# A change to a kernel

A Trainium2 kernel in Tile. Each change is traced through the code before it is run; then its result is given, and at the end why.

## The inputs

From the reference program:

~~~python
D_MODEL = 2048
BATCH = 1
SEQ = 256
DEPTH = 1
MIX_W = D_MODEL
DN_HEADS = 8
DN_HEAD_DIM = MIX_W // (2 * DN_HEADS)
DN_W = DN_HEADS * DN_HEAD_DIM
SB_HEADS = 8
SB_HEAD_DIM = MIX_W // (2 * SB_HEADS)
SB_W = SB_HEADS * SB_HEAD_DIM
CONV_K = 4
DN_CHUNK = 64
SB_BLOCK = 128
D_FF = ((8 * D_MODEL // 3 + 255) // 256) * 256
PLE_DIM = 256
RMS_EPS = 1e-6
L2_EPS = 1e-6
IN_SIZES = (DN_W, DN_W, DN_W, DN_W, DN_HEADS, DN_HEADS, SB_W, SB_W, SB_W)
IN_COLS = sum(IN_SIZES)
IN_SPLITS = tuple(int(s) for s in np.cumsum(IN_SIZES)[:-1])
kernel_name = "hybrid_deltanet_stickbreaking_macaron_block"
_drawn_inputs = setup_inputs
def setup_inputs(seed: int = 0) -> dict:
    key = jax.random.key(seed)
    ks = jax.random.split(key, 24)
    f32 = jnp.float32
    nrm = lambda k, shape, fan_in: jax.random.normal(k, shape, f32) * (fan_in ** -0.5)
    gain = lambda k, shape: 1.0 + 0.02 * jax.random.normal(k, shape, f32)
    dt = jnp.exp(jax.random.uniform(ks[20], (DEPTH, DN_HEADS), f32, np.log(1e-3), np.log(1e-1)))
    return {
        "x": jax.random.normal(ks[0], (BATCH, SEQ, D_MODEL), f32),
        "p": jax.random.normal(ks[1], (DEPTH, BATCH, SEQ, PLE_DIM), f32),
        "ffn1_norm": gain(ks[2], (DEPTH, D_MODEL)),
        "ffn1_w_gu": nrm(ks[3], (DEPTH, D_MODEL, 2 * D_FF), D_MODEL),
        "ffn1_w_down": nrm(ks[4], (DEPTH, D_FF, D_MODEL), D_FF),
        "mix_norm": gain(ks[5], (DEPTH, D_MODEL)),
        "w_in": nrm(ks[6], (DEPTH, D_MODEL, IN_COLS), D_MODEL),
        "dn_conv": nrm(ks[7], (DEPTH, CONV_K, 3 * DN_W), CONV_K),
        "dn_a_log": jnp.log(jax.random.uniform(ks[8], (DEPTH, DN_HEADS), f32, 1.0, 16.0)),
        "dn_dt_bias": dt + jnp.log(-jnp.expm1(-dt)),
        "dn_out_norm": gain(ks[9], (DEPTH, DN_HEAD_DIM)),
        "w_out": nrm(ks[10], (DEPTH, MIX_W, D_MODEL), MIX_W),
        "ffn2_norm": gain(ks[11], (DEPTH, D_MODEL)),
        "ffn2_w_gu": nrm(ks[12], (DEPTH, D_MODEL, 2 * D_FF), D_MODEL),
        "ffn2_w_down": nrm(ks[13], (DEPTH, D_FF, D_MODEL), D_FF),
        "ple_norm": gain(ks[14], (DEPTH, D_MODEL)),
        "ple_w_gate": nrm(ks[15], (DEPTH, D_MODEL, D_MODEL), D_MODEL),
        "ple_w_proj": nrm(ks[16], (DEPTH, PLE_DIM, D_MODEL), PLE_DIM),
        "final_norm": gain(ks[17], (D_MODEL,)),
    }
def setup_inputs(seed=0):
    import zlib
    import numpy as np
    out = dict(_drawn_inputs(seed))
    spreads = {}
    factors = {'ffn1_norm': 6.215,
     'mix_norm': 3.966,
     'dn_out_norm': 22.244,
     'ffn2_norm': 22.129,
     'ple_norm': 200.0,
     'final_norm': 22.538,
     'ple_w_gate': 30.872,
     'p': 8.0,
     'ple_w_proj': 8.0}
    for name, (base, spread) in spreads.items():
        noise = np.random.default_rng([zlib.crc32(name.encode()), seed]).standard_normal(out[name].shape)
        drawn = base * np.exp(spread * noise) if base else spread * noise
        out[name] = __import__('jax').numpy.asarray(drawn.astype(out[name].dtype))
    for name, factor in factors.items():
        out[name] = (out[name] * factor).astype(out[name].dtype)
    return out
~~~

## The kernel

This version passes the check below. Parts that the changes do not touch are left out, as marked.

~~~python
from contextlib import ExitStack
import numpy as np
import concourse.bass as bass
import concourse.tile as tile
from concourse import mybir
from concourse._compat import with_exitstack
from concourse.masks import make_identity
F32 = mybir.dt.float32
F32R = mybir.dt.float32r
AF = mybir.ActivationFunctionType
ALU = mybir.AluOpType
AX = mybir.AxisListType
P = 128
T = 256
D = 2048
DFF = 5632
NB = 512
KD = D // P
KF = DFF // P
H = 8
LEAD = 2
PARTS = ((0, 3), (3, 7), (7, 11))
NS = 4
NS_DOWN = tuple(3 if i1 - i0 == 4 else 2 for i0, i1 in PARTS)
W_IN_ORDER = (2, 0, 4, 3, 1, 5, 8, 10, 12, 9, 11, 13, 6, 7)
NS_BEHIND = 2
NS_OUT = 2
PLAIN = {"1": 2, "2": 1}
EPS = 1e-6
QSCALE = P ** -0.5
@with_exitstack
def block_kernel(ctx, tc, a, out):
    nc = tc.nc
    PSUM = bass.MemoryType.PSUM
    cp = ctx.enter_context(tc.tile_pool(name="cp", bufs=1))
    wp = ctx.enter_context(tc.tile_pool(name="wp", bufs=1))
    act = ctx.enter_context(tc.tile_pool(name="act", bufs=1))
    sm = ctx.enter_context(tc.tile_pool(name="sm", bufs=1))
    ps = ctx.enter_context(tc.tile_pool(name="ps", bufs=1, space=PSUM))
    def mm_ps(name):
        return ps.tile([P, NB], F32, tag="mm", name=name, bufs=4)
    def mx_ps(name):
        return ps.tile([P, NB], F32, tag="mx", name=name, bufs=4)
    lanes = Lanes(4)
    dr = ctx.enter_context(tc.tile_pool(name="dr", bufs=1, space=bass.MemoryType.DRAM))
    def weight_pair(src, pool=wp, bufs=3, parts=1):
        raw = wp.tile([P, 2, NB], F32, tag="raw", name="raw", bufs=4)
        hi = pool.tile([P, 2, NB], F32R, tag="whi", name="whi", bufs=bufs)
        lo = pool.tile([P, 2, NB], F32R, tag="wlo", name="wlo", bufs=bufs)
        for i in range(parts):
            j = slice(2 * i // parts, 2 * (i + 1) // parts)
            nc.sync.dma_start(out=raw[:, j, :], in_=src[:, j, :])
        for i in range(parts):
            j = slice(2 * i // parts, 2 * (i + 1) // parts)
            nc.scalar.copy(hi[:, j, :], raw[:, j, :])
            nc.vector.tensor_tensor(out=lo[:, j, :], in0=raw[:, j, :], in1=hi[:, j, :], op=ALU.subtract)
        return hi, lo
    order, split, done = [], [], [0, 0]
    def next_weights():
# ... lines 60 to 72 left out
        return split.pop(0)[1]
    def accumulate(outs, xs, nk):
        for g in range(nk // 2):
            whi, wlo = next_weights()
# ... lines 77 to 85 left out
            lanes.step()
    def products(ps_t, t, xs, ws, n):
        for g, (whi, wlo) in enumerate(ws):
            for j in range(2):
                k = 2 * g + j
                xh, xl = xs(k)
                c = slice(t * P, (t + 1) * P)
                nc.tensor.matmul(ps_t, xh[:, c], whi[:, j, n], start=k == 0, stop=False)
                nc.tensor.matmul(ps_t, xh[:, c], wlo[:, j, n], start=False, stop=False)
                nc.tensor.matmul(ps_t, xl[:, c], whi[:, j, n], start=False, stop=k == 2 * len(ws) - 1)
    zero = act.tile([P, NB], F32, tag="junk", name="zero", bufs=1)
    nc.vector.memset(zero[:, 0:P], 0.0)
    idle = mx_ps("idle")
    for _ in range(10):
        nc.tensor.matmul(idle[:, 0:P], zero[:, 0:P], zero[:, 0:P], start=True, stop=True)
    fill = sm.tile([P, 64], F32, tag="fill", name="fill")
    nc.gpsimd.memset(fill, 0.0)
    gains = cp.tile([P, 4, KD], F32, tag="gains", name="gains")
    nc.scalar.dma_start(out=gains, in_=a["gains"])
    h = act.tile([P, 2, D], F32, tag="h", name="h")
    ident = cp.tile([P, P], F32, tag="ident", name="ident")
    make_identity(nc, ident)
    mhalf = cp.tile([P, 2 * H], F32, tag="mhalf", name="mhalf")
    nc.vector.memset(mhalf, -0.5)
    warm = cp.tile([P, 16], F32, tag="warm", name="warm")
    nc.scalar.copy(warm, mhalf)
    def new_nT():
        hi = [act.tile([P, 4, T], F32R, tag="nTh", name="nTh", bufs=4) for _ in range(4)]
        lo = [act.tile([P, 4, T], F32R, tag="nTl", name="nTl", bufs=4) for _ in range(4)]
        return hi, lo
    def picker(hi, lo):
        return lambda k: (hi[k // 4][:, k % 4, :], lo[k // 4][:, k % 4, :])
    def split_scaled(hi, lo, src, gain):
        nc.scalar.activation(hi, src, AF.Copy, scale=gain)
        nc.vector.scalar_tensor_tensor(out=lo, in0=src, scalar=gain, in1=hi.bitcast(F32),
                                       op0=ALU.mult, op1=ALU.subtract)
    def transposed(src, dst=None):
        scr = dr.tile([P, 2, 4, P], F32, tag="scr", name="scr", bufs=2)
        tmp = [act.tile([P, 4, P], F32, tag="nat", name="tb", bufs=4) for _ in range(2)]
# ... lines 125 to 131 left out
        if dst is None:
            dst = [act.tile([P, 4, P], F32, tag="nat", name="tT", bufs=4) for _ in range(2)]
# ... lines 134 to 142 left out
        return dst
    def norm_block_behind(nT, which, j, tmp):
        hi, lo = nT
        yield
        tT = tmp()
        yield from transposed(lambda t: h[:, t, block(j)], tT)
        for kk in range(4):
            split_scaled(*(n[j][:, kk, :].rearrange("p (t q y) -> p (t q) y", t=2, q=4) for n in (hi, lo)),
                         tT[:, :, :, 32 * kk:32 * kk + 32].rearrange("p t q y -> p (t q) y"),
                         gains[:, which, 4 * j + kk:4 * j + kk + 1])
            if kk == 1:
                yield
    def norm_block(nT, which, j, tmp, new=mx_ps):
        if j < 3:
            lanes.add(0, norm_block_behind(nT, which, j, tmp))
            return
        hi, lo = nT
        for kk in range(2):
            tr = new("tr_n")
            for q in range(2):
                k = 4 * j + 2 * kk + q
                for t in range(2):
                    nc.tensor.transpose(tr[:, q * T + t * P:q * T + (t + 1) * P],
                                        h[:, t, k * P:(k + 1) * P], ident)
            for q in range(2):
                k = 4 * j + 2 * kk + q
                split_scaled(hi[j][:, 2 * kk + q, :], lo[j][:, 2 * kk + q, :],
                             tr[:, q * T:(q + 1) * T], gains[:, which, k:k + 1])
    def sumsq(stat, t, c, col):
        n = c.stop - c.start
        junk = act.tile([P, NB], F32, tag="junk", name="junk", bufs=1)
        nc.scalar.activation(junk[:, 0:n], h[:, t, c], AF.Square, accum_out=stat[:, t, col:col + 1])
    def block(j):
        return slice(j * NB, (j + 1) * NB)
    def new_stat():
        st = sm.tile([P, 2, 5], F32, tag="stat", name="stat", bufs=2)
        nc.vector.memset(st, 0.0)
        return st
    def rstd(stat, t=None):
        st, n = (stat, 2) if t is None else (stat[:, t:t + 1, :], 1)
        r = sm.tile([P, n], F32, tag="rstd", name="rstd", bufs=2)
        nc.vector.tensor_reduce(out=r, in_=st, axis=AX.X, op=ALU.add)
        nc.vector.tensor_scalar(out=r, in0=r, scalar1=1.0 / D, scalar2=EPS, op0=ALU.mult, op1=ALU.add)
        r2 = sm.tile([P, n], F32, tag="rstd2", name="rstd2", bufs=2)
        nc.gpsimd.tensor_tensor(out=r2, in0=r, in1=mhalf[:, 0:n], op=ALU.pow)
        return r2
    current, sides = [None], {}
    class Group:
        def __init__(self, kind, part, src, quarters, ns, bank, nb=0):
            self.kind, self.part, self.src, self.ns, self.nb, self.bank = kind, part, src, ns, nb, bank
            self.quarters, self.raw, self.first = quarters, {}, False
            self.last = part == len(PARTS) - 1
            self.banks = self.follower = None
            self.plain = [(b, g) for b in range(2) for g in range(ns, len(src[0]))]
            if kind == "dn" and nb == 0:
                self.plain.sort(key=lambda x: x[1] >= len(src[0]) - 2)
            elif kind == "behind":
                self.plain.sort(key=lambda x: x[1] // 2)
            self.sums = self.all_sums()
        def new_banks(self):
            new = mx_ps if self.bank else mm_ps
            self.banks = [new(x) for x in (("d0", "d1") * 2 if self.kind == "dn" else ("g0", "g1", "u0", "u1"))]
        def load(self, j, b):
            self.raw[j, b] = raw = current[0].tile([P, NS, NB], F32, tag=self.home[j, b], name="R")[:, 0:self.ns]
            self.queue.dma_start(out=raw, in_=self.quarters[b][j])
        def loads(self, last=None):
            free = [last.home[q] for q in ((0, 1), (1, 0), (1, 1), (0, 0))] if last else ["R0", "R1", "R2", "R3"]
            self.queue = nc.gpsimd if last else nc.sync
            use = (0, 0), (0, 1), (1, 1), (1, 0)
            self.home = dict(zip(use, free))
            return [("load", lambda q=q: self.load(*q)) for q in use]
        def all_sums(self):
            fp = current[0]
            def halved(j, b):
                w = self.raw[j, b]
                hi = fp.tile([P, NS, NB], F32R, tag="shi", name="shi", bufs=2)[:, 0:self.ns]
                lo = fp.tile([P, NS, NB], F32R, tag="slo", name="slo", bufs=2)[:, 0:self.ns]
                keep(nc.scalar.copy(hi, w))
                nc.vector.tensor_tensor(out=lo, in0=w, in1=hi, op=ALU.subtract)
                return hi, lo
            def keep(ins):
                return tc.keep_in_program_order(ins) if self.first == "2" else ins
            def add(x, y):
                keep(nc.vector.tensor_tensor(out=self.raw[x], in0=self.raw[x], in1=self.raw[y], op=ALU.add))
            def add_loaded(x, y):
                if self.first:
                    return add(x, y)
                nc.gpsimd.dma_start(out=self.raw[x], in_=self.quarters[y[1]][y[0]], accum_op=ALU.add)
            for i, q in enumerate(((0, 0), (0, 0), (0, 0), (0, 1), (1, 0), (1, 1), (0, 0))):
                ws = halved(*q)
                if i == 0:
                    add((0, 0), (0, 1))
                    add_loaded((0, 1), (1, 1))
                elif i == 1:
                    add((0, 0), (1, 1))
                elif i == 2:
                    add_loaded((0, 0), (1, 0))
                yield ws
        def product(self, i):
# ... lines 242 to 252 left out
            def add(out, x, op):
                part = act.tile([P, NB], F32, tag="nat", name="part", bufs=4)
                nc.scalar.copy(part, x)
                nc.vector.tensor_tensor(out=out, in0=out, in1=part, op=op)
# ... lines 257 to 259 left out
            elif i == 3:
                add(c21, c22, ALU.subtract)
                add(c22, c12, ALU.add)
    def sources(name, blk):
        q, pairs = a[name + "q"][blk], a[name][blk]
        return [q[:, :, g, :].rearrange("j p n -> p j n") for g in range(q.shape[2])] + \
            [pairs[g] for g in range(pairs.shape[0])], q
    def plain(group, b, g, xs):
        whi, wlo = next_weights()
        for j in range(2):
            k = 2 * g + j
            xh, xl = xs(k)
            st, sp = not group.ns and k == 0, k == 2 * len(group.src[b]) - 1
            for t in range(2):
                c = slice(t * P, (t + 1) * P)
                o = group.banks[2 * b + t]
                nc.tensor.matmul(o, xh[:, c], whi[:, j, :], start=st, stop=False, skip_group_check=True)
                nc.tensor.matmul(o, xh[:, c], wlo[:, j, :], start=False, stop=False, skip_group_check=True)
                nc.tensor.matmul(o, xl[:, c], whi[:, j, :], start=False, stop=sp, skip_group_check=True)
        lanes.step()
    def plan(n):
        groups = []
        for p, (i0, i1) in enumerate(PARTS):
            for i in range(i0, i1):
                plain = PLAIN[n]
                if i < plain:
                    src = [([a[f"w_gu{n}0"][2 * i + b][g] for g in range(KD // 2)], None) for b in range(2)]
                else:
                    src = [sources("w_gu" + n, 2 * (i - plain) + b) for b in range(2)]
                groups.append(Group("gu", p, [x[0] for x in src], [x[1] for x in src], NS if i >= plain else 0,
                                    len(groups) % 2))
            for nb in (0, 2):
                src = [sources(f"w_down{n}{p}", nb + b) for b in range(2)]
                groups.append(Group("dn", p, [x[0] for x in src], [x[1] for x in src], NS_DOWN[p], len(groups) % 2, nb))
        if n == "2":
            src = [sources("w_behind", b) for b in range(2)]
            groups.append(Group("behind", len(PARTS), [x[0] for x in src], [x[1] for x in src], NS_BEHIND,
                                len(groups) % 2))
        if n == "1":
            groups[0].plain.sort(key=lambda x: x[1])
        made, carried = [], []
        for i, group in enumerate(groups):
            group.follower = follower = groups[i + 1] if i + 1 < len(groups) else None
            after = groups[i + 2] if i + 2 < len(groups) else None
            n_plain = len(group.plain)
            at, loads, carried = [], {0: carried}, []
            if follower is not None and follower.ns:
                first = 8 if not group.ns else 4 if follower.kind == "behind" else \
                    1 if group.kind == follower.kind else 2
                at = [min(first + j, n_plain - 1) for j in range(7)]
                if not group.ns:
                    follower.first = n
                    loads.setdefault(max(at[0] - 5, 0), []).extend(follower.loads())
                if after is not None and after.ns:
                    *three, last = after.loads(follower)
                    for x, one in zip((4, 5, 6), three):
                        loads.setdefault(at[x], []).append(one)
                    carried = [last]
            todo = []
            for j, (b, g) in enumerate(group.plain):
                todo.append(("plain", (b, g)))
                order.append(("pair", group.src[b][g]))
                if group.kind == "behind" and g == KD // 2 - 1:
                    order.append(("pair", a["w_pp"][b]))
                for x in range(7):
                    if at and at[x] == j:
                        todo.append(("seventh", x))
                        order.append(("sum", follower))
                order.extend(loads.get(j, []))
            made.append((group, todo))
        return made
    def plan_out():
        src = [[a["w_out0"][b][g] for g in range(KD // 2)] for b in range(2)]
        one = Group("wo", 0, src, [None] * 2, 0, 0)
        src = [sources("w_out", b) for b in range(2)]
        two = Group("wo", 0, [x[0] for x in src], [x[1] for x in src], NS_OUT, 1, 2)
        one.follower, two.first = two, "wo"
        made = []
        for group in (one, two):
            todo = []
            for j, (b, g) in enumerate(group.plain):
                todo.append(("plain", (b, g)))
                order.append(("pair", group.src[b][g]))
                if group is one and 8 <= j < 15:
                    todo.append(("seventh", j - 8))
                    order.append(("sum", two))
                if group is one and j == 3:
                    order.extend(two.loads())
            made.append((group, todo))
        return made
    ffn_plan = {"1": plan("1")}
    order += [("pair", a["w_in"][blk][g]) for blk in W_IN_ORDER for g in range(KD // 2)]
    out_plan = plan_out()
    ffn_plan["2"] = plan("2")
    order += [("pair", a["w_pg"][2][g]) for g in range(KD // 2)] + [("pair", a["w_pp"][2])]
    order.append(("pair", a["w_pp"][3]))
    def halves(kind, his, los, ns, wait=0):
        for _ in range(wait):
            yield
        fp = current[0]
        sh = fp.tile([P, NS, 2, 2, P], F32R, tag="Sh", name="Sh")
        sl = fp.tile([P, NS, 2, 2, P], F32R, tag="Sl", name="Sl")
        def side(i, g):
            if i in (0, 4, 6):
                k, t = 2 * (g % 2) + (i > 0), i // 6
                c = slice(t * P, (t + 1) * P)
                return his[g // 2][:, k, c], los[g // 2][:, k, c]
            j, t = {1: (1, 1), 2: (0, 0), 3: (0, 1), 5: (1, 0)}[i]
            return sh[:, g, j, t, :], sl[:, g, j, t, :]
        sides[kind] = side
        for g0 in range(0, ns, 2):
# ... lines 371 to 376 left out
            if n == 2:
                x = fp.tile([P, 2 * NB], F32, tag="sil", name="S")
            else:
                x = act.tile([P, NB], F32, tag="nat", name="S", bufs=4)
# ... lines 381 to 391 left out
    def ffn(n, nT, r, scale, next_norm, stat):
        xs = picker(*nT)
        late = callable(r)
        with tc.tile_pool(name="ffn", bufs=1) as fp:
            hTh, hTl = [], []
            def down_input(u, sil, th, tl, last):
# ... lines 398 to 402 left out
                tb = fp.tile([P, 4, 2, P], F32, tag="tT", name="tb")
# ... lines 404 to 408 left out
                scr = dr.tile([P, 4, 2, P], F32, tag="scr2", name="scr2", bufs=2)
# ... lines 410 to 412 left out
                tT = fp.tile([P, 4, 2, P], F32, tag="tT", name="tT")
# ... lines 414 to 423 left out
            def gated(g):
                sil = fp.tile([P, 2, NB], F32, tag="sil", name="sil")
                for t in range(2):
                    nc.scalar.activation(sil[:, t, :], g[t], AF.Silu, scale=r[:, t:t + 1])
                return sil
# ... lines 429 to 431 left out
            for group, todo in ffn_plan[n]:
# ... lines 433 to 446 left out
                for kind, one in todo:
# ... lines 448 to 450 left out
                    b, g = one
                    plain(group, b, g, (lambda k: picker(hTh, hTl)(4 * i0 + k)) if dn else xs)
                    if g < len(group.src[b]) - 1:
                        continue
                    outs = group.banks[2 * b:2 * b + 2]
                    if dn:
                        nb = group.nb + b
                        for t in range(2):
# ... lines 459 to 461 left out
                            if group.last:
                                sumsq(stat, t, block(nb), nb)
                        if group.last:
                            norm_block(nxt, next_norm, nb, lambda: fp.tile([P, 2, 4, P], F32, tag="tT", name="tT"),
                                       mm_ps if group.follower or n == "2" else mx_ps)
                            lanes.advance(0)
                    elif b == 0:
                        if not late:
                            sil = gated(outs)
                    else:
                        if late:
                            r = r()
                            sil = gated(group.banks[0:2])
                            late = False
                        th = fp.tile([P, 4, T], F32R, tag="hTh", name="hTh", bufs=max(i1 - i0 for i0, i1 in PARTS))
                        tl = fp.tile([P, 4, T], F32R, tag="hTl", name="hTl", bufs=max(i1 - i0 for i0, i1 in PARTS))
                        hTh.append(th)
                        hTl.append(tl)
                        i0, i1 = PARTS[group.part]
                        last = (3 if i1 - i0 == 4 else 2) if len(hTh) == i1 else 0
                        gen = down_input(outs, sil, th, tl, last)
# ... lines 483 to 488 left out
    nT = new_nT()
    def load_x(k0):
        xp = act.tile([P, 2, T], F32, tag="nat", name="xT", bufs=4)
        if k0 == 0:
            nc.sync.dma_start(out=xp[:, 0, :], in_=a["xT"][:, 0, :])
            nc.scalar.dma_start(out=xp[:, 1, :], in_=a["xT"][:, 1, :])
        else:
            nc.sync.dma_start(out=xp, in_=a["xT"][:, k0:k0 + 2, :])
        for k in (k0, k0 + 1):
            split_scaled(nT[0][k // 4][:, k % 4, :], nT[1][k // 4][:, k % 4, :], xp[:, k - k0, :],
                         gains[:, 0, k:k + 1])
    stat = new_stat()
    r_first = []
    def first_loads():
        todo = [(t, j) for t in range(2) for j in range(4)]
        xs_at = {2 * k - 1 if k < 4 else k + 3: 2 * k for k in range(1, KD // 2)}
        for i in range(1, 16):
# ... lines 506 to 510 left out
            if 7 <= i < 15:
                t, j = todo[i - 7]
                sumsq(stat, t, block(j), j)
            yield
        r_first.append(rstd(stat))
    load_x(0)
    lanes.add(0, first_loads())
    def r1():
        lanes.drain()
        return r_first[0]
    stat2 = new_stat()
    nT = ffn("1", nT, r1, 0.5, 1, stat2)
    stat = stat2
    r = rstd(stat)
    stat = new_stat()
    nT = mixer(tc, nc, a, act, mm_ps, mx_ps, accumulate, picker, new_nT, norm_block, sumsq, block, lanes, transposed,
               nT, r, h, stat, ident, mhalf, out_plan, plain, halves, current)
    r = rstd(stat)
    stat = new_stat()
    nT = ffn("2", nT, r, 0.5, 3, stat)
    r = rstd(stat)
    with tc.tile_pool(name="fin", bufs=1) as fp:
        fg = fp.tile([P, D], F32, tag="fg", name="fg")
        nc.scalar.dma_start(out=fg, in_=a["final_norm"].broadcast_to([P, D]))
        ph = fp.tile([P, 2, T], F32R, tag="ph", name="ph")
        pl = fp.tile([P, 2, T], F32R, tag="pl", name="pl")
        def split_p():
            pT = act.tile([P, 2, T], F32, tag="nat", name="pT", bufs=4)
            nc.sync.dma_start(out=pT, in_=a["pT"])
            for _ in range(3):
                yield
            nc.scalar.copy(ph, pT)
            nc.vector.tensor_tensor(out=pl, in0=pT, in1=ph, op=ALU.subtract)
        lanes.add(2, split_p())
        stat = new_stat()
        hf = fp.tile([P, 2, D], F32, tag="hf", name="hf")
        xs = picker(*nT)
        def gated(e, gt, c, t, col):
            n = c.stop - c.start
            s = act.tile([P, NB], F32, tag="nat", name="sg", bufs=4)[:, 0:n]
            nc.scalar.activation(s, gt, AF.Sigmoid, scale=r[:, t:t + 1])
            nc.vector.tensor_tensor(out=s, in0=e, in1=s, op=ALU.mult)
            nc.vector.tensor_tensor(out=h[:, t, c], in0=h[:, t, c], in1=s, op=ALU.add)
            sumsq(stat, t, c, col)
            nc.vector.tensor_tensor(out=hf[:, t, c], in0=h[:, t, c], in1=fg[:, c], op=ALU.mult)
        def embed(new):
            e = [new("e") for _ in range(2)]
            accumulate(e, lambda k: (ph[:, k, :], pl[:, k, :]), 2)
            return e
        group, todo = ffn_plan["2"][-1]
        for _, (nb, g) in todo:
# ... lines 562 to 588 left out
class Lanes:
    def __init__(self, n):
        self.q = [[] for _ in range(n)]
    def add(self, lane, gen):
        self.q[lane].append(gen)
    def advance(self, lane):
        if self.q[lane]:
            try:
                next(self.q[lane][0])
            except StopIteration:
                self.q[lane].pop(0)
    def step(self):
        for lane in range(len(self.q)):
            self.advance(lane)
    def finish(self, lane):
        while self.q[lane]:
            self.advance(lane)
    def drain(self):
        while any(self.q):
            self.step()
def mixer(tc, nc, a, act, mm_ps, mx_ps, accumulate, picker, new_nT, norm_block, sumsq, block, lanes, transposed,
          nT, r, h, stat, ident, mhalf, out_plan, plain, halves, current):
    xs = picker(*nT)
    C64 = P // 2
    CONV, CHAIN, STICK, SYSTEM = 0, 1, 2, 3
    blocks = list(W_IN_ORDER)
    with tc.tile_pool(name="mix", bufs=1) as mp, \
            tc.tile_pool(name="dram", bufs=1, space=bass.MemoryType.DRAM) as dp:
        one = mp.tile([P, 1], F32, tag="one", name="one")
        nc.gpsimd.memset(one, 1.0)
        tri = mp.tile([P, P], F32, tag="tri", name="tri")
# ... lines 620 to 623 left out
        conv = mp.tile([P, 3 * H, 4], F32, tag="conv", name="conv")
        nc.scalar.dma_start(out=conv, in_=a["conv"])
        onorm = mp.tile([P, P], F32, tag="onorm", name="onorm")
        nc.scalar.dma_start(out=onorm, in_=a["dn_out_norm"].broadcast_to([P, P]))
        alog = mp.tile([P, H], F32, tag="alog", name="alog")
        nc.scalar.dma_start(out=alog, in_=a["a_log"].broadcast_to([P, H]))
        dtb = mp.tile([P, H], F32, tag="dtb", name="dtb")
        nc.scalar.dma_start(out=dtb, in_=a["dt_bias"].broadcast_to([P, H]))
        Z = mp.tile([P, H, P], F32, tag="Z", name="Z")
        nc.gpsimd.memset(Z, 0.0)
        X = mp.tile([P, H, C64], F32, tag="X", name="X")
        nc.gpsimd.memset(X, 0.0)
        def natural(blk):
            assert blk == blocks.pop(0)
            o = [mm_ps("pj") for _ in range(2)]
            accumulate(o, xs, KD)
            return o
        def to_sbuf(o, dst=None):
            res = []
            for t in range(2):
                s = dst[t] if dst else act.tile([P, NB], F32, tag="nat", name="nat", bufs=4)
                nc.scalar.activation(s, o[t], AF.Copy, scale=r[:, t:t + 1])
                res.append(s)
            return res
        def transpose_pair(nat, pr):
            tr = mx_ps("tr_p")
            for q in range(2):
                for t in range(2):
                    nc.tensor.transpose(tr[:, q * T + t * P:q * T + (t + 1) * P],
                                        nat[t][:, (2 * pr + q) * P:(2 * pr + q + 1) * P], ident)
            return tr
        def transpose4(name, src):
            tr = mx_ps(name)
            for c in range(4):
                nc.tensor.transpose(tr[:, c * P:(c + 1) * P], src(c), ident)
            return tr
        def bc(x):
            return x.rearrange("p (c o) -> p c o", o=1).broadcast_to([P, 4, P])
        def v3(x):
            return x.rearrange("p (c e) -> p c e", c=4)
        def s2(name):
            return mp.tile([P, NB], F32, tag="s2", name=name, bufs=4)
        def w4(name, dt=F32):
            return mp.tile([P, 4 * T], dt, tag="w4", name=name, bufs=6)
        def small(name):
            return mp.tile([P, 2, H], F32, tag=name, name=name)
        xa, beta, nbeta, g, tmp = small("xa"), small("beta"), small("nbeta"), small("g"), small("tmp")
        sB, eG, eT = small("sB"), small("eG"), small("eT")
        cs = mp.tile([P, 3, 2, H], F32, tag="cs", name="cs")
        gc, g1, g2 = cs[:, 0], cs[:, 1], cs[:, 2]
        decayed = []
        def decay_and_beta():
            wab = mp.tile([P, KD, 16], F32, tag="sol", name="wabr")
# ... lines 677 to 679 left out
            wpads = [mp.tile([P, 4, P], F32R, tag="s2", name="wpad", bufs=4) for _ in range(2)]
            for wpad in wpads:
                nc.vector.memset(wpad.bitcast(F32), 0.0)
            abT_ps = mx_ps("abT")
            for n in range(KD // 4 + 1):
                for k in range(max(4 * n - 4, 0), 4 * n):
                    xh, xl = xs(k)
                    w = wpads[k // 4 % 2][:, k % 4, :]
                    nc.tensor.matmul(abT_ps[:, 0:T], w, xh, start=k == 0, stop=False)
                    nc.tensor.matmul(abT_ps[:, 0:T], w, xl, start=False, stop=k == KD - 1)
                if n < KD // 4:
                    w, ws = wpads[n % 2], wab[:, 4 * n:4 * n + 4, :]
                    nc.scalar.copy(w[:, :, 0:16], ws)
                    nc.vector.tensor_tensor(out=w[:, :, 32:48], in0=ws, in1=w[:, :, 0:16].bitcast(F32),
                                            op=ALU.subtract)
                yield
                if n < KD // 4:
                    yield
            abT = s2("abT")[0:48, 0:T]
# ... lines 699 to 703 left out
            ab = mp.tile([P, 2, 16], F32, tag="ab", name="ab")
# ... lines 705 to 714 left out
            ea = mp.tile([P, H], F32, tag="ea", name="ea")
# ... lines 716 to 741 left out
        fill = mp.tile([P, 88], F32, tag="fill", name="fill")
        nc.gpsimd.memset(fill, 0.0)
        knq = [[mp.tile([P, 4, 2, P], F32, tag="kq", name="knq", bufs=4) for _ in range(2)] for _ in range(2)]
        kdec = [mp.tile([P, NB], F32, tag="kd", name="kdec", bufs=2) for _ in range(2)]
        vn_ = [w4("v").rearrange("p (t x) -> p t x", t=2) for _ in range(2)]
        rq = [mp.tile([P, 8], F32, tag="rq", name="rq", bufs=2) for _ in range(2)]
        ready = [0, 0]
        def rnorm(tr, ss, t):
            for c in range(4):
                junk = act.tile([P, NB], F32, tag="junk", name="junk", bufs=1)
                nc.scalar.activation(junk[:, 0:P], tr[:, c * P:(c + 1) * P], AF.Square,
                                     accum_out=ss[:, t * 4 + c:t * 4 + c + 1])
        def inv_sqrt(ss, dst):
            nc.vector.tensor_scalar(out=dst, in0=ss, scalar1=EPS, scalar2=None, op0=ALU.add)
            nc.gpsimd.tensor_tensor(out=dst, in0=dst, in1=mhalf[:, 0:8], op=ALU.pow)
        def conv_silu(nat, part, hg):
            y = mp.tile([P, 4 * T + P], F32, tag="cT", name="cT", bufs=4)[:, 0:4 * T]
            trp = [transpose_pair(nat, pr) for pr in range(2)]
            for pr in range(2):
                for q in range(2):
                    c = 2 * pr + q
                    x = trp[pr][:, q * T:(q + 1) * T]
                    yc = y[:, c * T:(c + 1) * T]
                    w = conv[:, part * H + hg * 4 + c, :]
                    nc.scalar.activation(yc, x, AF.Copy, scale=w[:, 3:4])
                    for s in (1, 2, 3):
                        nc.vector.scalar_tensor_tensor(out=yc[:, s:], in0=x[:, 0:T - s], scalar=w[:, 3 - s:4 - s],
                                                       in1=yc[:, s:], op0=ALU.mult, op1=ALU.add)
                    yield
            if part == 0:
                yv = y.rearrange("p (c t x) -> p c t x", c=4, t=2)
                for t in range(2):
                    nc.scalar.activation(knq[hg][t][:, :, 1, :], yv[:, :, t, :], AF.Silu)
                src = lambda c, t: knq[hg][t][:, c, 1, :]
            else:
                nc.scalar.activation(y, y, AF.Silu)
                src = lambda c, t: y[:, c * T + t * P:c * T + (t + 1) * P]
            yield
            if (part, hg) == (1, 0):
                yield
            trs = [transpose4("tr_b", lambda c: src(c, t)) for t in range(2)]
            if part == 2:
                for t in range(2):
                    nc.scalar.copy(vn_[hg][:, t], trs[t])
            else:
                ss = mp.tile([P, 8], F32, tag="ss", name="ss", bufs=2)
                for t in range(2):
                    rnorm(trs[t], ss, t)
                if part == 0:
                    inv_sqrt(ss, rq[hg])
                else:
                    inv_sqrt(ss, ss)
                    yield
                    yield
                    kns = [kdec[hg], s2("kn1")]
                    for t in range(2):
                        tc.keep_in_program_order(
                            nc.vector.tensor_tensor(out=v3(kns[t]), in0=v3(trs[t]), in1=bc(ss[:, t * 4:t * 4 + 4]),
                                                    op=ALU.mult))
                    yield
                    yield
                    for t in range(2):
                        tr = transpose4("tr_kn", lambda c: kns[t][:, c * P:(c + 1) * P])
                        nc.scalar.copy(knq[hg][t][:, :, 0, :], v3(tr))
            ready[hg] += 1
            yield
        def dn_block(part, hg):
            nat = to_sbuf(natural(2 * part + hg))
            lanes.add(CONV, conv_silu(nat, part, hg))
        o_nat = [mp.tile([P, 2, NB], F32, tag="onat", name="onat", bufs=2) for _ in range(2)]
        systems, solved, chain_done = {}, [False, False], [False, False]
        def system(hg):
            hs = slice(hg * 4, hg * 4 + 4)
            kq = knq[hg]
            while not decayed:
                yield
            dec = w4("dec").rearrange("p (t c i) -> p t c i", t=2, c=4)
            for t in range(2):
                gb = transpose4("gb", lambda c: gc[:, t, hg * 4 + c:hg * 4 + c + 1].broadcast_to([P, P]))
                for b, s in ((0, gc), (C64, sB)):
                    nc.vector.tensor_tensor(out=dec[:, t, :, b:b + C64], in0=v3(gb)[:, :, b:b + C64],
                                            in1=bc(s[:, t, hs])[:, :, 0:C64], op=ALU.subtract)
                nc.gpsimd.affine_select(out=dec[:, t], in_=dec[:, t], pattern=[[0, 4], [1, P]],
                                        compare_op=ALU.is_ge, fill=-1e30, base=0, channel_multiplier=-1)
                nc.scalar.activation(dec[:, t], dec[:, t], AF.Exp)
            yield
            yield
            while ready[hg] < 3:
                yield
            nc.vector.tensor_tensor(out=v3(kdec[hg]), in0=v3(kdec[hg]), in1=bc(eT[:, 0, hs]), op=ALU.mult)
            AT = w4("AT").rearrange("p (t c i) -> p t c i", t=2, c=4)
            for t in range(2):
                for pr in range(2):
                    kk = mx_ps("kk").rearrange("p (c w i) -> p c w i", c=2, w=2)
                    for q in range(2):
                        c = 2 * pr + q
                        nc.tensor.matmul(kk[:, q], kq[t][:, c, 0, :], kq[t][:, c], start=True, stop=True)
                    nc.vector.tensor_tensor(out=AT[:, t, 2 * pr:2 * pr + 2], in0=kk[:, :, 1, :],
                                            in1=dec[:, t, 2 * pr:2 * pr + 2], op=ALU.mult)
                    for q in range(2):
                        c = 2 * pr + q
                        nc.vector.scalar_tensor_tensor(out=dec[:, t, c], in0=kk[:, q, 0, :],
                                                       scalar=nbeta[:, t, hg * 4 + c:hg * 4 + c + 1], in1=dec[:, t, c],
                                                       op0=ALU.mult, op1=ALU.mult)
                yield
            N = dec.rearrange("p t c i -> p (t c) i")
            sc = dp.tile([H, 4, 32, 32], F32, tag="sc", name="sc", bufs=2)
            for b in range(4):
                nc.sync.dma_start(out=sc[:, b].rearrange("x j i -> j x i"),
                                  in_=N[32 * b:32 * b + 32, :, 32 * b:32 * b + 32])
            while hg and not solved[0]:
                yield
            L = mp.tile([P, 4 * T], F32, tag="lt", name="L")
            nc.sync.dma_start(out=L, in_=sc.rearrange("x b j i -> (x b) (j i)")
                              .rearrange("q (o n) -> q o n", o=1).broadcast_to([32, 4, 1024]))
            sol = mp.tile([P, 8, 32], F32, tag="sol", name="sol")
            nc.sync.dma_start(out=sol, in_=a["eye32"].rearrange("(o g) n -> o g n", o=1).broadcast_to([32, 4, 256]))
            for _ in range(5):
                yield
            systems[hg] = AT, N, L, sol
        def chain(hg):
# ... lines 863 to 869 left out
            for i in range(1, 32):
                pm = mp.tile([P, 8, 32], F32, tag="pm", name="pm")
# ... lines 872 to 876 left out
            sc2 = dp.tile([H, 4, 32, 32], F32, tag="sc2", name="sc2", bufs=2)
# ... lines 878 to 918 left out
            def each(pst, lhs, rhs):
                for c in range(4):
                    cc = slice(c * P, (c + 1) * P)
                    nc.tensor.matmul(pst[:, cc], lhs(c), rhs[:, cc], start=True, stop=True)
# ... lines 923 to 929 left out
            S = s2("S")
# ... lines 931 to 937 left out
            R = s2("R")
# ... lines 939 to 952 left out
            coef = mp.tile([P, 8], F32, tag="coef", name="coef", bufs=2)
# ... lines 954 to 971 left out
        sb_ready = [0, 0]
        def sb_transposed(nat, dst, part, hg):
            if part == 0:
                parts = yield from transposed(lambda t: nat[t])
                qv = dst.rearrange("p (c t q y) -> p t q c y", c=4, t=2, q=4)
                for t in range(2):
                    nc.scalar.copy(qv[:, t], parts[t].rearrange("p q (c y) -> p q c y", c=4))
            else:
                yield from transposed(lambda t: nat[t], dst.rearrange("p (t q x) -> p t q x", t=2, q=4))
            sb_ready[hg] += 1
        def sb_block(part, hg):
            full = mp.tile([P, 4 * T], F32, tag="sb", name="sb", bufs=6)
            o = natural(8 + 2 * part + hg)
            (sq, sk, sv)[part].append(full)
            if part < 2:
                lanes.add(CONV, sb_transposed(to_sbuf(o), full, part, hg))
            else:
                to_sbuf(o, [full[:, t * NB:(t + 1) * NB] for t in range(2)])
                sb_ready[hg] += 1
        sbT = ([], [])
        def stick_a(hd):
# ... lines 993 to 998 left out
            st = mp.tile([P, 3, P + T], F32, tag="cT", name="st", bufs=4)
# ... lines 1000 to 1013 left out
        def stick_b(st):
            at = mx_ps("at")
            for b in range(3):
                nc.tensor.transpose(at[:, b * P:(b + 1) * P], st[:, 0, b * P:(b + 1) * P], ident)
            nc.scalar.copy(st[:, 1], at[:, 0:P + T])
        def stick_c(hd, st):
            hg, c = hd // 4, hd % 4
            aT = st[:, 1]
            o = mx_ps("so")
            nc.tensor.matmul(o[:, 0:T], sv[hg][:, c * P:(c + 1) * P], aT[:, 0:T], start=True, stop=False)
            nc.tensor.matmul(o[:, P:T], sv[hg][:, NB + c * P:NB + (c + 1) * P], aT[:, T:T + P], start=False, stop=True)
            hi, lo = sbT[0][hg][:, c, :], sbT[1][hg][:, c, :]
            nc.scalar.copy(hi, o[:, 0:T])
            nc.vector.tensor_tensor(out=lo, in0=o[:, 0:T], in1=hi, op=ALU.subtract)
        def stick():
            while not chain_done[0] or 1 not in systems:
                yield
            for part in range(2):
                sbT[part].append(mp.tile([P, 4, T], F32R, tag="kq", name="sbT", bufs=4))
# ... lines 1033 to 1046 left out
        def gate(y, hg):
# ... lines 1048 to 1051 left out
            yT = mp.tile([P, 4 * T + P], F32, tag="cT", name="yT", bufs=4)[:, 0:4 * T] \
                .rearrange("p (t q x) -> p t q x", t=2, q=4)
            yield from transposed(lambda t: y[t], yT)
            if hg == 0:
                th, tl = (mp.tile([P, 4 * T], F32R, tag="sb", name="dnT", bufs=6)
                          .rearrange("p (c x) -> p c x", c=4) for _ in range(2))
            else:
                th, tl = (mp.tile([P, 4, T], F32R, tag="kq", name="dnT", bufs=4) for _ in range(2))
            for t in range(2):
# ... lines 1061 to 1063 left out
                nc.vector.tensor_tensor(out=lo, in0=tv, in1=hi, op=ALU.subtract)
            dnT[0].append(th)
            dnT[1].append(tl)
        lanes.add(CHAIN, decay_and_beta())
        for hg in range(2):
            for part in (1, 0, 2):
                dn_block(part, hg)
            lanes.add(SYSTEM, system(hg))
            lanes.add(CHAIN, chain(hg))
        lanes.add(STICK, stick())
        for hg in range(2):
            for part in range(3):
                sb_block(part, hg)
        for hg in range(2):
            zp = natural(6 + hg)
            y = [act.tile([P, NB], F32, tag="nat", name="zg", bufs=4) for _ in range(2)]
            for t in range(2):
# ... lines 1081 to 1083 left out
        def pick(k):
            oT, hg = ((dnT, 0), (sbT, 0), (sbT, 1), (dnT, 1))[k // 4]
            while len(oT[0]) <= hg or oT is sbT and lanes.q[STICK]:
                lanes.step()
            return oT[0][hg][:, k % 4, :], oT[1][hg][:, k % 4, :]
        class Borrowed:
            n = 0
            def tile(self, shape, dt, tag, name, bufs=None):
                if tag == "sil":
                    return mp.tile([P, 4 * T + P], dt, tag="cT", name=name, bufs=4)[:, 0:2 * NB]
                if tag in ("Sh", "Sl"):
                    return mp.tile([P, 4 * T], dt, tag="sb", name=name, bufs=6) \
                        .rearrange("p (g j t y) -> p g j t y", g=2, j=2, t=2)
                if tag == "shi":
                    x = mp.tile([P, 2, NB], dt, tag="onat", name=name, bufs=2)
                elif tag == "slo":
                    self.n += 1
                    x = mp.tile([P, 2, NB], dt, tag="lt" if self.n % 2 else "Z", name=name)
                else:
                    x = w4(name, dt).rearrange("p (g n) -> p g n", g=2)
                return x
        current[0] = Borrowed()
        pick(0)
        lanes.add(CHAIN, halves("wo", dnT[0][0:1], dnT[1][0:1], NS_OUT))
        for group, todo in out_plan:
            if group.banks is None:
                group.new_banks()
            for kind, one in todo:
# ... lines 1112 to 1123 left out
                norm_block(nxt, 2, nb, lambda: mp.tile([P, 4 * T + P], F32, tag="cT", name="tT", bufs=4)[:, 0:4 * T]
                           .rearrange("p (t q x) -> p t q x", t=2, q=4))
    return nxt
def _blocks(w, cols=NB):
    k, n = w.shape
    return np.ascontiguousarray(w.reshape(k // 256, 2, P, n // cols, cols).transpose(3, 0, 2, 1, 4))
def _parted(m, name, b, ns):
    m[name + "q"] = np.ascontiguousarray(b[:, :ns].transpose(0, 3, 2, 1, 4))
    m[name] = np.ascontiguousarray(b[:, ns:])
def _layout(i):
# ... lines 1134 to 1136 left out
    m["x"] = np.ascontiguousarray(x)
    m["xT"] = np.ascontiguousarray(x.T.reshape(KD, P, T).transpose(1, 0, 2))
    gains = np.stack([f["ffn1_norm"][0], f["mix_norm"][0], f["ffn2_norm"][0], f["ple_norm"][0]])
    m["gains"] = np.ascontiguousarray(gains.reshape(4, KD, P).transpose(2, 0, 1))
    for n in "12":
        b = _blocks(f[f"ffn{n}_w_gu"][0])
        nb = DFF // NB
        b = np.stack([b[:nb], b[nb:]], axis=1).reshape(b.shape)
        m[f"w_gu{n}0"] = np.ascontiguousarray(b[:2 * PLAIN[n]])
        _parted(m, f"w_gu{n}", b[2 * PLAIN[n]:], NS)
        b = _blocks(f[f"ffn{n}_w_down"][0])
        for p, (i0, i1) in enumerate(PARTS):
            _parted(m, f"w_down{n}{p}", b[:, 2 * i0:2 * i1], NS_DOWN[p])
    _parted(m, "w_behind", _blocks(f["ple_w_gate"][0])[0:2], NS_BEHIND)
    w = f["w_in"][0]
    m["w_in"] = _blocks(np.concatenate([w[:, :4096], w[:, 4112:]], axis=1))
    m["w_ab"] = np.ascontiguousarray(w[:, 4096:4112].reshape(KD, P, 16).transpose(1, 0, 2))
    m["conv"] = np.ascontiguousarray(f["dn_conv"][0].reshape(4, 3 * H, P).transpose(2, 1, 0))
    m["a_log"] = np.ascontiguousarray(f["dn_a_log"].reshape(1, H))
    m["dt_bias"] = np.ascontiguousarray(f["dn_dt_bias"].reshape(1, H))
    m["dn_out_norm"] = np.ascontiguousarray(f["dn_out_norm"].reshape(1, P))
    wo = f["w_out"][0]
    b = _blocks(np.concatenate([wo[:512], wo[1024:], wo[512:1024]], axis=0))
    m["w_out0"] = np.ascontiguousarray(b[0:2])
    _parted(m, "w_out", b[2:4], NS_OUT)
    m["eye32"] = np.eye(32, dtype=np.float32).reshape(4, 256)
    m["w_pg"] = _blocks(f["ple_w_gate"][0])
    m["w_pp"] = np.ascontiguousarray(_blocks(f["ple_w_proj"][0])[:, 0])
    m["pT"] = np.ascontiguousarray(f["p"][0, 0].T.reshape(2, P, T).transpose(1, 0, 2))
    m["final_norm"] = np.ascontiguousarray(f["final_norm"].reshape(1, D))
    return m
def kernel(**inputs):
# ... lines 1169 to 1172 left out
    for name, v in _layout(inputs).items():
        arrays[f"in_{name}"] = v
        aps[name] = nc.dram_tensor(f"in_{name}", v.shape, mybir.dt.from_np(v.dtype), kind="ExternalInput").ap()
    out = nc.dram_tensor("out_dram", (T, D), F32, kind="ExternalOutput").ap()
# ... lines 1177 to 1181 left out
~~~

## The check

Each version is built for the chip and then run in the instruction-level simulator with its race detector on. The run must end, and the outputs must be finite and agree with the reference within bounds. A version can fail by a data race, a semaphore race, a deadlock, NaN or inf, wrong values, a read of memory that it has not written, or a refusal by the build. The simulator fills memory that was never written with NaN and refuses most reads of bytes that still belong to an earlier tile. Tile gives a tile its slot at its first write; tiles of one tag take their slots in the order in which the code first writes them, while other ready work may be reordered; a deadlock over slots is found when the kernel is built.

## Change 1, to the kernel above

~~~diff
--- before.py
+++ after.py
@@ -291,10 +291,8 @@
             for nb in (0, 2):
                 src = [sources(f"w_down{n}{p}", nb + b) for b in range(2)]
                 groups.append(Group("dn", p, [x[0] for x in src], [x[1] for x in src], NS_DOWN[p], len(groups) % 2, nb))
-        if n == "2":
-            src = [sources("w_behind", b) for b in range(2)]
-            groups.append(Group("behind", len(PARTS), [x[0] for x in src], [x[1] for x in src], NS_BEHIND,
-                                len(groups) % 2))
+        src = [sources("w_behind" + n, b) for b in range(2)]
+        groups.append(Group("behind", len(PARTS), [x[0] for x in src], [x[1] for x in src], NS_BEHIND, len(groups) % 2))
         if n == "1":
             groups[0].plain.sort(key=lambda x: x[1])
         made, carried = [], []
@@ -319,7 +317,7 @@
             for j, (b, g) in enumerate(group.plain):
                 todo.append(("plain", (b, g)))
                 order.append(("pair", group.src[b][g]))
-                if group.kind == "behind" and g == KD // 2 - 1:
+                if group.kind == "behind" and n == "2" and g == KD // 2 - 1:
                     order.append(("pair", a["w_pp"][b]))
                 for x in range(7):
                     if at and at[x] == j:
@@ -348,7 +346,7 @@
             made.append((group, todo))
         return made
     ffn_plan = {"1": plan("1")}
-    order += [("pair", a["w_in"][blk][g]) for blk in W_IN_ORDER for g in range(KD // 2)]
+    order += [("pair", a["w_in"][blk][g]) for blk in W_IN_ORDER[2:] for g in range(KD // 2)]
     out_plan = plan_out()
     ffn_plan["2"] = plan("2")
     order += [("pair", a["w_pg"][2][g]) for g in range(KD // 2)] + [("pair", a["w_pp"][2])]
@@ -463,7 +461,7 @@
                                 sumsq(stat, t, block(nb), nb)
                         if group.last:
                             norm_block(nxt, next_norm, nb, lambda: fp.tile([P, 2, 4, P], F32, tag="tT", name="tT"),
-                                       mm_ps if group.follower or n == "2" else mx_ps)
+                                       mm_ps)
                             lanes.advance(0)
                     elif b == 0:
                         if not late:
@@ -524,7 +522,8 @@
     r = rstd(stat)
     stat = new_stat()
     nT = mixer(tc, nc, a, act, mm_ps, mx_ps, accumulate, picker, new_nT, norm_block, sumsq, block, lanes, transposed,
-               nT, r, h, stat, ident, mhalf, out_plan, plain, halves, current)
+               nT, r, h, stat, ident, mhalf, out_plan, plain, halves, current,
+               ffn_plan["1"][-1])
     r = rstd(stat)
     stat = new_stat()
     nT = ffn("2", nT, r, 0.5, 3, stat)
@@ -607,7 +606,7 @@
         while any(self.q):
             self.step()
 def mixer(tc, nc, a, act, mm_ps, mx_ps, accumulate, picker, new_nT, norm_block, sumsq, block, lanes, transposed,
-          nT, r, h, stat, ident, mhalf, out_plan, plain, halves, current):
+          nT, r, h, stat, ident, mhalf, out_plan, plain, halves, current, in_first):
     xs = picker(*nT)
     C64 = P // 2
     CONV, CHAIN, STICK, SYSTEM = 0, 1, 2, 3
@@ -680,7 +679,7 @@
             wpads = [mp.tile([P, 4, P], F32R, tag="s2", name="wpad", bufs=4) for _ in range(2)]
             for wpad in wpads:
                 nc.vector.memset(wpad.bitcast(F32), 0.0)
-            abT_ps = mx_ps("abT")
+            abT_ps = mm_ps("abT")
             for n in range(KD // 4 + 1):
                 for k in range(max(4 * n - 4, 0), 4 * n):
                     xh, xl = xs(k)
@@ -805,8 +804,8 @@
                         nc.scalar.copy(knq[hg][t][:, :, 0, :], v3(tr))
             ready[hg] += 1
             yield
-        def dn_block(part, hg):
-            nat = to_sbuf(natural(2 * part + hg))
+        def dn_block(part, hg, o=None):
+            nat = to_sbuf(o or natural(2 * part + hg))
             lanes.add(CONV, conv_silu(nat, part, hg))
         o_nat = [mp.tile([P, 2, NB], F32, tag="onat", name="onat", bufs=2) for _ in range(2)]
         systems, solved, chain_done = {}, [False, False], [False, False]
@@ -1065,8 +1064,14 @@
             dnT[0].append(th)
             dnT[1].append(tl)
         lanes.add(CHAIN, decay_and_beta())
+        group, todo = in_first
+        for _, (b, kp) in todo:
+            plain(group, b, kp, xs)
+            if kp == KD // 2 - 1:
+                blk = blocks.pop(0)
+                dn_block(blk // 2, blk % 2, group.banks[2 * b:2 * b + 2])
         for hg in range(2):
-            for part in (1, 0, 2):
+            for part in ((1, 0, 2) if hg else (2,)):
                 dn_block(part, hg)
             lanes.add(SYSTEM, system(hg))
             lanes.add(CHAIN, chain(hg))
@@ -1147,9 +1152,10 @@
         b = _blocks(f[f"ffn{n}_w_down"][0])
         for p, (i0, i1) in enumerate(PARTS):
             _parted(m, f"w_down{n}{p}", b[:, 2 * i0:2 * i1], NS_DOWN[p])
-    _parted(m, "w_behind", _blocks(f["ple_w_gate"][0])[0:2], NS_BEHIND)
+    _parted(m, "w_behind2", _blocks(f["ple_w_gate"][0])[0:2], NS_BEHIND)
     w = f["w_in"][0]
     m["w_in"] = _blocks(np.concatenate([w[:, :4096], w[:, 4112:]], axis=1))
+    _parted(m, "w_behind1", m["w_in"][list(W_IN_ORDER[0:2])], NS_BEHIND)
     m["w_ab"] = np.ascontiguousarray(w[:, 4096:4112].reshape(KD, P, 16).transpose(1, 0, 2))
     m["conv"] = np.ascontiguousarray(f["dn_conv"][0].reshape(4, 3 * H, P).transpose(2, 1, 0))
     m["a_log"] = np.ascontiguousarray(f["dn_a_log"].reshape(1, H))
~~~

### Trace

1. The diff in order.
- `plan`: both plans end in a `"behind"` group, reading `"w_behind" + n`; touches `order`, `raw`, and tags `shi`, `slo`, `R0`..`R3`.
- `plan`: the `w_pp` pairs stay with n == "2".
- `order`: `W_IN_ORDER[2:]`, two blocks fewer.
- `norm_block` call: always `mm_ps`.
- `mixer` call and signature: extra argument `in_first`.
- `decay_and_beta`: `abT_ps` moves from tag `mx` to tag `mm`.
- `dn_block`: optional `o`.
- mixer start: 12 `plain` calls with lane steps, each block's last one followed by its `dn_block` call; the hg = 0 loop keeps part 2 only.
- `_layout`: `w_behind2`, `w_behind1` and their `q` arrays.

2. Names and shapes. `sources` reads `a[name + "q"][blk]` and `a[name][blk]`. `_parted(m, "w_behind1", m["w_in"][list(W_IN_ORDER[0:2])], NS_BEHIND)` writes both names. `m["w_in"]` is (14, 8, 128, 2, 512), the selection is (2, 8, 128, 2, 512), the quarters (2, 2, 128, 2, 512) and the pairs (2, 6, 128, 2, 512). This is the layout of `w_behind2`, so names and shapes agree.

3. Which columns are computed? W_IN_ORDER starts 2, 0, 4. Half b = 0 is block 2, giving `dn_block(1, 0)`; b = 1 is block 0, giving `dn_block(0, 0)`. The remaining loop asks for `natural(4)`, and `blocks` then starts with 4. The assert holds and the weight order matches.

4. Plan order. The 11 gu and 6 dn groups give the behind group index 17, so its banks are `mx`. Its `plain` list, g = 2..7 sorted by g // 2, is (0,2)(0,3)(1,2)(1,3)(0,4)(0,5)(1,4)(1,5)(0,6)(0,7)(1,6)(1,7). The last dn group has 2 × (8 − 3) = 10 plains; with first = 4, `at` is 4..9, 9. All seven sums fall inside the ffn, while its pool is open. Lines 433 to 446, which set up the sevenths and leave out the behind group, are left out; no verdict rests on them.

5. PSUM. Could four live `mx` tiles block the mixer? `abT` now takes an `mm` bank, and group 16's `mm` banks are drained before the mixer. The first `conv_silu` starts after `to_sbuf` has read banks 0 and 1, and takes two `tr_p`. Only two steps follow before banks 2 and 3 are read too. If the hidden tail of `decay_and_beta` wants an `mx` bank, the ScalarE copies freeing banks 0 and 1 do not depend on it. This closes with ready work being reorderable. `tr_n` in `mm_ps` needs two banks, and nb = 2 has already released two.

6. Reads of nT. Plain indices 0..3 use block 1, index 4 uses block 2, index 8 uses block 3. `decay_and_beta` reads k 0..3 at step 5, 4..7 at step 7, 8..11 at step 9, 12..15 at step 11. Block 2 is first needed after four steps, as with g = 4 of a `natural`; nothing arrives earlier than before. The scale r is still applied in `to_sbuf`.

7. Lane timing is the real change: two blocks now cost 12 steps instead of 16, while lane CONV has the same work. Tag `nat` has bufs=4, and each `to_sbuf(o)` takes two. Yields in `conv_silu`: four in the q loop, one after Silu, one at the end, so 6; part 1 adds 2 + 2, and (1, 0) one more, so 11 and 10. The StopIteration costs one further step.
Block completion now: 2 at step 10, 0 at 12, 4 at 20, 3 at 28, 1 at 36, 5 at 44, 8 at 52, 10 at 60, 12 at 68.
Lane CONV now, taking it as empty on entry: (1,0) 11..21, ends 22; (0,0) 23..28, ends 29; (2,0) 30..35, ends 36; (1,1) 37..46, ends 47; (0,1) 48..53, ends 54; (2,1) 55..60, ends 61; `sb_transposed` of block 8 starts at 62. Leftover lane 0 work would only make this later.

8. Is `nat` ever overcommitted in the dn part? Each `conv_silu` reads its pair at its first step, in `transpose_pair`. At 20: pairs of 0 and 4. At 28: pair 0 was read at 23, leaving 4 and 3. At 36: 4 read at 30, leaving 3 and 1. At 44: 3 read at 37, leaving 1 and 5. At 52: 1 read at 48, leaving 5 and 8. At 60: 5 read at 55, leaving 8 and 10. Never more than four, so these close.

9. What happens at step 62? `sb_transposed(nat8, ...)` with part == 0 calls `transposed(lambda t: nat[t])`, which makes `tmp = [act.tile(... tag="nat", name="tb", bufs=4) ...]` and, as `dst is None`, two more tiles `tT` of `nat`. All four slots hold pair 8 and pair 10, both first written earlier in the code. Pair 10 is read only by the next generator in lane CONV, whose own tiles come after these in tag order.
Lines 125 to 131 and 134 to 142 are left out, so both natural readings are followed. If `tmp` is written from `src` (as `tb`, then `scr`, then `tT` are made in `down_input`), `tb` needs a slot that only reading pair 8 into `tb` can free. If `src` goes to `scr` first, pair 8's two slots go to the two `tb`, and `tT`, made from them, finds none. Both wait for ever, barring a finer interleave of `tb` and `tT` in the hidden lines.

10. Was that situation present before? With eight steps per block, completion was 8, 16, 24, 32, 40, 48, 56, 64. Lane: (1,0) 9..19, (0,0) 21..26, (2,0) 28..33, (1,1) 35..44, (0,1) 46..51, (2,1) 53..58, ends 59, block 8's transpose starts at 60. Block 10's `to_sbuf` came after step 64, so `tb` was written before pair 10 and had slots: pair 8 plus two free. Now 62 comes after 60, and that order is inverted. The four missing steps and the two-step later start make the difference.

11. Remaining places. Copying `o[t]` through `to_sbuf(o or ...)` takes a non-empty list, so the banks are used. No operand reaches an engine it may not use: GpSimd gets no PSUM operand, which the Trainium skill's PSUM page forbids. `w_pp` pairs stay out of plan 1, so the weight stream keeps its order.

12. Weighing. Arithmetic, names, weight order and PSUM banks close. The one fault found is slot exhaustion of `nat` at block 8's transpose, independent of schedule because tag order follows the code; it would be reported when the kernel is built. The remaining doubt is the hidden body of `transposed`. The forecast is a deadlock over slots.

Verdict before the run: it deadlocks (chance of passing: 17 in 100).

### Result

The version deadlocked.

~~~text
DeadlockException: Deadlock detected!
Tile stat_15126 (needed by I-15127, InstMemset from kernel.py::179) is waiting for a slot of tag 'stat' (without tag= or offset=, a tile's tag is its name) of pool 'sm' (bufs=2); all of that tag's slots are held by stat_5590, stat_9731.
Tile tb_7443 (needed by I-7445, InstStreamTranspose from kernel.py::126) is waiting for a slot of tag 'nat' of pool 'act' (bufs=4); all of that tag's slots are held by nat_7111, nat_7113, nat_7387, nat_7389.
Tile pj_7910 (needed by I-7918, InstMatmult from kernel.py::83) is waiting for a slot of tag 'mm' of pool 'ps' (bufs=4); all of that tag's slots are held by pj_7392, pj_7393, pj_7650, pj_7651.
Tile whi_7950 (needed by I-7953, InstTensorCopy from kernel.py::55) is waiting for a slot of tag 'whi' (without tag= or offset=, a tile's tag is its name) of pool 'wp' (bufs=3); all of that tag's slots are held by whi_7843, whi_7861, whi_7913.
Tile raw_8110 (needed by I-8113, InstDMACopy from kernel.py::52) is waiting for a slot of tag 'raw' (without tag= or offset=, a tile's tag is its name) of pool 'wp' (bufs=4); all of that tag's slots are held by raw_7949, raw_7992, raw_8050, raw_8084.
If the tiles on a line above must be live at the same time, raise bufs= for their tag or give some of them another tag.
  line 1183, in kernel: with tile.TileContext(nc) as tc:
~~~

## Trying a fix

Step 9 found this: `tb_7443`, made by `transposed` for block 8, waits on tag `nat` (bufs=4); `nat_7111`, `nat_7113` are block 8's pair, `nat_7387`, `nat_7389` block 10's. Step 10 gives the inverted order, 62 after 60, so the lanes need their missing steps back before block 4.

~~~diff
--- before.py
+++ after.py
@@ -1071,4 +1071,6 @@
                 blk = blocks.pop(0)
                 dn_block(blk // 2, blk % 2, group.banks[2 * b:2 * b + 2])
+        for _ in range(6):
+            lanes.step()
         for hg in range(2):
             for part in ((1, 0, 2) if hg else (2,)):
~~~

Block 4 now completes at step 26 and block 10 at 66, while block 8's transpose still starts at 62. From block 4 on, every block and lane CONV run two steps later than in the passing kernel, so their order matches it. Pair 0 is read at 23, before 26. Only `decay_and_beta` runs relatively earlier, its tiles still ahead of `kn1`. A hidden fault in the early sums or hidden lane code remains possible. Chance of passing: 77 in 100.

The patched version passed the check.

The pass bears out that block 10's pair has to come after block 8's `tb`; the patched version was not run on a chip. It cures the fault: 66 follows 62. By count two steps would already put block 10's pair after `tb`, so six may be more than needed; whether two would suffice for the later `nat` tiles rests on left-out lines. No `plain` product is issued between the six. "Only `decay_and_beta` runs relatively earlier" is false: block 0 completes at 12, not 18. That its tiles stay ahead of `kn1` fits the printed `wpad` and `abT`; for any others it rests on left-out lines.

## Why change 1 failed

The rule, from the check's text and borne out by the message: tiles of one tag take slots in the order in which the code first writes them. A pair read by a later generator of a lane must therefore not take the slots that the generator before it needs for its scratch tiles. Before the change a start at 60 against block 10 at 64 protected these lines. The waits on `mm`, `whi`, `raw` and `stat` are likely consequences.

On a chip. The build stops while the instructions are being ordered, so no program exists and nothing reaches a chip.

The trace in hindsight. The forecast was right. Steps 7, 9 and 10 decided it, and their numbers hold when recounted. The result settles step 9's open alternative: `tb` is the waiting tile and a stream transpose writes it, so the first reading applies. Step 9 rested on the left-out body of `transposed`, and step 7 on the assumption that lane CONV was empty on entry; the order of the ids agrees with the finding. Steps 4 and 5 leaned on left-out lines of `ffn` and `decay_and_beta`, without bearing on it. Step 6's "nothing arrives earlier than before" is false as to when the blocks of `nT` are first read: plain index 0 reads block 1, where a `natural` reads it only at g = 2. The failure does not turn on this.

To carry over. When a change shortens or reorders a stretch that steps background generators, recount the step at which each generator makes its scratch tiles against the step at which the foreground takes the next tiles of the same tag. Check especially a generator that allocates while still holding its inputs in that tag.
